# A change to a kernel

A Trainium2 kernel in raw Bass for eight cores. Each change is traced through the code before it is run; then its result is given, and at the end why.

## The inputs

From the reference program:

~~~python
D_MODEL = 1024
BATCH = 32
SEQ = 2048
DEPTH = 1
DEC_BATCH = 32
DEC_SEQ = 32
PAST_LEN = 4096
CHUNK = 64
D_MIX = D_MODEL
D_LRU = D_MIX // 2
D_CONV = D_MIX - D_LRU
LRU_HEADS = 8
LRU_HEAD_DIM = D_LRU // LRU_HEADS
LRU_CONV_W = 4
LRU_C = 8.0
CM_KERNEL = 31
D_FF = ((8 * D_MODEL // 3 + 127) // 128) * 128
N_MOD = 9
EPS = 1e-6
ADA_SCALE = 0.02
kernel_name = "hybrid_rglru_conformer_stream_step"
def setup_inputs(seed: int = 0) -> dict:
    key = jax.random.key(seed)
    ks = jax.random.split(key, 40)
    def nrm(k, shape, scale):
        return jax.random.normal(k, shape, jnp.float32) * scale
    def gain(k, shape):
        return 1.0 + 0.1 * jax.random.normal(k, shape, jnp.float32)
    u = jax.random.uniform(ks[21], (DEPTH, D_LRU), jnp.float32, minval=0.9, maxval=0.999)
    a_base = u ** (1.0 / LRU_C)
    lru_lambda = jnp.log(a_base) - jnp.log1p(-a_base)
    return {
        "x_prompt": nrm(ks[0], (BATCH, SEQ, D_MODEL), 1.0),
        "x_sample": nrm(ks[1], (DEC_BATCH, DEC_SEQ, D_MODEL), 1.0),
        "state_lru_h": nrm(ks[2], (DEPTH, DEC_BATCH, D_LRU), 0.5),
        "state_lru_conv": nrm(ks[3], (DEPTH, DEC_BATCH, LRU_CONV_W - 1, D_LRU), 1.0),
        "state_cm_conv": nrm(ks[4], (DEPTH, DEC_BATCH, CM_KERNEL - 1, D_CONV), 1.0),
        "c_prompt": nrm(ks[5], (BATCH, D_MODEL), 1.0),
        "c_sample": nrm(ks[6], (DEC_BATCH, D_MODEL), 1.0),
        "w_ada": nrm(ks[7], (DEPTH, D_MODEL, N_MOD * D_MODEL), ADA_SCALE),
        "b_ada": nrm(ks[8], (DEPTH, N_MOD * D_MODEL), 0.01),
        "ffn1_g": gain(ks[9], (DEPTH, D_MODEL)),
        "ffn1_wg": nrm(ks[10], (DEPTH, D_MODEL, D_FF), D_MODEL ** -0.5),
        "ffn1_wu": nrm(ks[11], (DEPTH, D_MODEL, D_FF), D_MODEL ** -0.5),
        "ffn1_wd": nrm(ks[12], (DEPTH, D_FF, D_MODEL), D_FF ** -0.5),
        "mix_g": gain(ks[13], (DEPTH, D_MODEL)),
        "w_in": nrm(ks[14], (DEPTH, D_MODEL, 2 * D_LRU + 2 * D_CONV), D_MODEL ** -0.5),
        "lru_conv_w": nrm(ks[15], (DEPTH, LRU_CONV_W, D_LRU), LRU_CONV_W ** -0.5),
        "lru_conv_b": nrm(ks[16], (DEPTH, D_LRU), 0.01),
        "lru_wa": nrm(ks[17], (DEPTH, LRU_HEADS, LRU_HEAD_DIM, LRU_HEAD_DIM), LRU_HEAD_DIM ** -0.5),
        "lru_ba": nrm(ks[18], (DEPTH, D_LRU), 0.01),
        "lru_wx": nrm(ks[19], (DEPTH, LRU_HEADS, LRU_HEAD_DIM, LRU_HEAD_DIM), LRU_HEAD_DIM ** -0.5),
        "lru_bx": nrm(ks[20], (DEPTH, D_LRU), 0.01),
        "lru_lambda": lru_lambda,
        "cm_dw_w": nrm(ks[22], (DEPTH, CM_KERNEL, D_CONV), CM_KERNEL ** -0.5),
        "cm_dw_b": nrm(ks[23], (DEPTH, D_CONV), 0.01),
        "cm_ln_g": gain(ks[24], (DEPTH, D_CONV)),
        "cm_ln_b": nrm(ks[25], (DEPTH, D_CONV), 0.01),
        "out_g_lru": gain(ks[26], (DEPTH, D_LRU)),
        "out_g_conv": gain(ks[27], (DEPTH, D_CONV)),
        "w_out": nrm(ks[28], (DEPTH, D_MIX, D_MODEL), D_MIX ** -0.5),
        "ffn2_g": gain(ks[29], (DEPTH, D_MODEL)),
        "ffn2_wg": nrm(ks[30], (DEPTH, D_MODEL, D_FF), D_MODEL ** -0.5),
        "ffn2_wu": nrm(ks[31], (DEPTH, D_MODEL, D_FF), D_MODEL ** -0.5),
        "ffn2_wd": nrm(ks[32], (DEPTH, D_FF, D_MODEL), D_FF ** -0.5),
        "final_g": gain(ks[33], (D_MODEL,)),
    }
~~~

## The kernel

This version passes the check below. Parts that the changes do not touch are left out, as marked.

~~~python
import contextlib
import numpy as np
import concourse.bass as bass
import concourse.mybir as mybir
from concourse.bass_utils import run_bass_kernel_spmd
F32 = mybir.dt.float32
BF16 = mybir.dt.bfloat16
AF = mybir.ActivationFunctionType
ALU = mybir.AluOpType
NCORES = 8
D = 1024
DFF = 2816
NJ = DFF // 128
DL = 512
SEQ = 2048
DSEQ = 32
NPT = 4 * SEQ
NST = 4 * DSEQ
NTOK = NPT + NST
NSEQ = 8
EPS = 1e-6
NT = 512
COLS = ([(0, 0, SEQ)] + [(4 + q, SEQ + DSEQ * q, SEQ + DSEQ * (q + 1)) for q in range(4)]
        + [(i, NST + SEQ * i, NST + SEQ * (i + 1)) for i in range(1, 4)])
SMALL = 4480
def _tiles(p):
    r = []
    c = 0
    for n in [(512, 256, 256, 384, 384, 384), (256, 512, 512, 512, 384)][p] + (512,) * 12:
        r.append((c, n))
        c += n
    return r
class Heap:
    @staticmethod
    def push(h, x):
        h.append(x)
        i = len(h) - 1
        while i and h[i] < h[(i - 1) >> 1]:
            p = (i - 1) >> 1
            h[i], h[p] = h[p], h[i]
            i = p
    @staticmethod
    def pop(h):
        last = h.pop()
        if not h:
            return last
        top = h[0]
        i, n = 0, len(h)
        while True:
            c = 2 * i + 1
            if c >= n:
                break
            if c + 1 < n and h[c + 1] < h[c]:
                c += 1
            if not h[c] < last:
                break
            h[i] = h[c]
            i = c
        h[i] = last
        return top
class _FakeIns:
    def then_inc(self, *a, **k):
        return self
class _FakeEng:
    def __init__(self):
        self.rec = []
    def __getattr__(self, name):
        def f(*a, **kw):
            self.rec.append((name, a, kw))
            return _FakeIns()
        return f
def _esz(ap):
    return 2 if ap.dtype == BF16 else 4
def _free(ap):
    n = 1
    for d in ap.shape[1:]:
        n *= int(d)
    return n
# ... lines 79 to 81 left out
    def __init__(self, pool):
        self.pool = pool
        self.b = None
        self.uses = 0
    def __getitem__(self, ix):
        if Bank.probe is not None:
            Bank.probe.add(self)
            return Bank.tensors[3][ix]
        return Bank.tensors[self.b][ix]
class Prog:
    ENGS = ('pe', 'act', 'dve', 'pool', 'sp')
    TBL = {AF.Sqrt: ('sqrt_and_others',), AF.Silu: ('silu_and_others',),
# ... lines 94 to 96 left out
    WINDOW = 900
    NSEM = {'sp': 64, 'pool': 24}
    def __init__(self, nc):
        self.nc = nc
        self.ops = []
        self.track = {}
        self.base = nc.sbuf_base + 31 & ~31
        self.banks = {}
        self.untracked = set()
        self.coll = None
        self.free = {'m': [3, 4, 5], 's': [6]}
    def sb(self, name, shape, dt, off):
        return self.nc.alloc_sbuf_tensor_at(name, list(shape), dt, offset=self.base + off)
    def bytes_of(self, ap):
# ... lines 111 to 130 left out
        free = dims[1:] or [(1, 1)]
# ... lines 132 to 144 left out
    def tokens(self, aps):
        d = {}
        for ap in aps:
            if ap.tensor.name not in self.untracked:
                toks, m = self.bytes_of(ap)
                for t in toks:
                    d[t] = d.get(t, 0) | m
        return d.items()
    @staticmethod
    def quad(p0, n):
        m = 0
        for q in range(p0 // 32, (p0 + n - 1) // 32 + 1):
            m |= 1 << q
        return m
    def add(self, eng, fn, grp=None, cost=None, lat=None, bat=None, dly=0.0, rd=(), wr=(), aft=()):
        if self.coll is not None:
            Bank.probe = set()
# ... lines 162 to 219 left out
        ops.append(dict(eng=eng, fn=fn, deps=deps, dma=dma, grp=grp, cost=cost or c, lat=lat or l, tbl=tbl, bat=bat, dly=dly))
        return idx
    def fits_banks(self, entry):
        need = [b.pool for b in entry[3] if b.b is None]
        return all(need.count(x) <= len(self.free[x]) for x in need)
    def put(self, entry):
        eng, fn, kw, bs = entry
        for b in bs:
            if b.b is None:
                b.b = self.free[b.pool].pop(0)
        self.add(eng, fn, **kw)
        for b in bs:
            b.uses -= 1
            if not b.uses:
                self.free[b.pool].append(b.b)
# ... lines 235 to 298 left out
        def ready(i):
            Heap.push(later[ops[i]['eng']], (rt[i], i))
# ... lines 301 to 303 left out
        left = n
# ... lines 305 to 377 left out
    def fits(o, tbl):
        return o['tbl'] is None or tbl in o['tbl']
    def emit(self, stack):
# ... lines 381 to 383 left out
        E = self.ENGS
# ... lines 385 to 451 left out
        esem = {e: stack.enter_context(nc.semaphore("s_" + e)) for e in E}
        dsem = {s: stack.enter_context(nc.semaphore("d_%s%d" % s)) for s in sorted(dcnt)}
        block = stack.enter_context(nc.Block())
        def run(en, eng):
            for i in self.order[en]:
                o = ops[i]
                for d in o['waits']:
                    p = ops[d]
                    if p['dma']:
                        eng.wait_ge(dsem[p['sem']], p['val'])
                    else:
                        eng.wait_ge(esem[p['eng']], p['val'])
                if o.get('load'):
                    eng.preload_act_table_set(o['load'])
                ins = o['fn'](eng)
                if o['dma']:
                    ins.then_inc(dsem[o['sem']], 16)
                elif o.get('used'):
                    ins.then_inc(esem[en], 1)
            if en == 'sp':
                for s, v in sorted(dcnt.items()):
                    eng.wait_ge(dsem[s], v)
        @block.tensor
        def _(e):
            run('pe', e)
        @block.scalar
        def _(e):
            run('act', e)
        @block.vector
        def _(e):
            run('dve', e)
        @block.gpsimd
        def _(e):
            run('pool', e)
        @block.sync
        def _(e):
            run('sp', e)
def build_program():
    nc = bass.Bass("TRN2", target_bir_lowering=False)
    S = Prog(nc)
    es = contextlib.ExitStack()
    def din(name, shape):
        a = nc.dram_tensor(name, list(shape), F32, kind="ExternalInput").ap()
        S.untracked.add(a.tensor.name)
        return a
    def dout(name, shape):
        a = nc.dram_tensor(name, list(shape), F32, kind="ExternalOutput").ap()
        S.untracked.add(a.tensor.name)
        return a
    def dint(name, shape, dt=F32):
        return nc.dram_tensor(name, list(shape), dt, kind="Internal").ap()
# ... lines 503 to 519 left out
    o_cm = dout("o_cm", [128, 4 * NSEQ * 30])
    def segs_of(c0, n):
        r = []
        c = c0
        while c < c0 + n:
            s, lo, hi = next(x for x in COLS if x[1] <= c < x[2])
            e = min(hi, c0 + n)
            r.append((s, c - c0, e - c, c - lo))
            c = e
        return r
    FA, FB = _tiles(0), _tiles(1)
    NF = len(FB)
    NA = len(FA)
    MIX = []
    home = []
    for t, (c0, n) in enumerate(FB):
        for i in range(0, n, 256):
            MIX.append((c0 + i, min(256, n - i)))
            home.append((t, i))
    x1d = dint("x1", [128, 8 * NTOK]).rearrange("p (k n) -> p k n", k=8)
    hmd = dint("hm", [128, 8 * NTOK], BF16).rearrange("p (k n) -> p k n", k=8)
    S.untracked |= {x1d.tensor.name, hmd.tensor.name}
    xdk = xd.rearrange("p (k n) -> p k n", k=8)
    ydk = yd.rearrange("p (k n) -> p k n", k=8)
    def blocks(name, c0, n):
        return [(name, b) for b in range(c0 // 128, (c0 + n) // 128)]
    wguB = dint("wguB", [NJ, 128, 2 * 8 * 128], BF16)
    wddB = dint("wddB", [8, 128, NJ * 128], BF16)
    winB = dint("winB", [16, 128, 8 * 128], BF16)
    woutB = dint("woutB", [128, 8 * D], BF16)
    cud = [dint("cu_%d" % s, [128, 4, 31 + (SEQ if s < 4 else DSEQ)], BF16) for s in range(NSEQ)]
    PS = [es.enter_context(nc.psum_tensor("ps%d" % i, [128, 512], F32)) for i in range(8)]
    for i in range(8):
        S.banks[PS[i].name] = i
    so = [0]
    def small(name, shape, dt):
        n = int(np.prod(shape[1:])) * (2 if dt == BF16 else 4)
        o = so[0]
        so[0] += (n + 31) & ~31
        assert so[0] <= SMALL, so[0]
        return S.sb(name, shape, dt, o)
    AB_A = small("AB_A", [128, 3, 8, NSEQ], F32)
    AB_B = small("AB_B", [128, 3, 8, NSEQ], F32)
    AB_G = small("AB_G", [128, 3, 8, NSEQ], F32)
# ... lines 564 to 573 left out
    LCH = small("LCH", [128, 4, 16], F32)
# ... lines 575 to 581 left out
    class Lay:
        def __init__(self, off):
            self.off = off
        def __call__(self, name, shape, dt):
            n = int(np.prod(shape[1:])) * (2 if dt == BF16 else 4)
            o = self.off
            self.off += (n + 63) & ~63
            assert S.base + W0 + self.off <= nc.sbuf_usable_end, (name, self.off)
            return S.sb(name, shape, dt, W0 + o)
    def kn(ap, n):
        return ap.rearrange("p (k n) -> p k n", n=n)
    def mod_kind(kk, slab, bank, aft=()):
        k3, role = kk // 3, kk % 3
        W, K = (512, 8) if kk < 3 else (128, 4)
# ... lines 596 to 602 left out
                def mm(e, g=g, sl=sl, k0=k0):
                    for c in range(W // 128):
                        ch = g * (W // 128) + c
                        for k in range(K):
                            r = e.matmul(PS[bank][:, ch * 8:ch * 8 + 8], lhsT=sl[:, k, c * 128:(c + 1) * 128],
                                         rhs=cT[:, k0 + k, :], start=(k0 + k == 0), stop=(k0 + k == 7))
                    return r
                S.add('pe', mm)
        src = PS[bank][:, 0:64].rearrange("p (k s) -> p k s", s=8)
        bias = badT[:, kk * 8:kk * 8 + 8].unsqueeze(2).to_broadcast([128, 8, 8])
# ... lines 613 to 620 left out
    def rstd(out, ps, n):
        bid[0] += 1
        b = bid[0]
        S.add('act', lambda e: e.activation(out=out, in_=ps() if callable(ps) else ps, func=AF.Ln, scale=1.0 / n, bias=epsc[:, 0:1]), bat=b)
        S.add('act', lambda e: e.activation(out=out, in_=out, func=AF.Exp, scale=-0.5), bat=b)
    def hprime(out, x, rs, k3, k, segs):
        for (s, o, n, _) in segs:
            S.add('dve', lambda e, s=s, o=o, n=n: e.scalar_tensor_tensor(
                out=out[:, o:o + n], in0=x[:, o:o + n], scalar=AB_A[:, k3, k, s:s + 1], in1=rs[:, o:o + n],
                op0=ALU.mult, op1=ALU.mult))
        for (s, o, n, _) in segs:
            S.add('dve', lambda e, s=s, o=o, n=n: e.tensor_scalar(
                out=out[:, o:o + n], in0=out[:, o:o + n], scalar1=AB_B[:, k3, k, s:s + 1], scalar2=None, op0=ALU.add))
    def resid(x, ps, k3, k, segs):
        for (s, o, n, _) in segs:
            S.add('dve', lambda e, s=s, o=o, n=n: e.scalar_tensor_tensor(
                out=x[:, o:o + n], in0=(ps() if callable(ps) else ps)[:, o:o + n], scalar=AB_G[:, k3, k, s:s + 1], in1=x[:, o:o + n],
                op0=ALU.mult, op1=ALU.add))
    def mmg(out, pairs, start=True, stop=True):
        def f(e):
            o = out() if callable(out) else out
            for i, (l, r) in enumerate(pairs):
                x = e.matmul(o, lhsT=l, rhs=r, start=start and i == 0, stop=stop and i == len(pairs) - 1)
            return x
        S.add('pe', f)
    LA = Lay(0)
# ... lines 647 to 651 left out
    XO = LA.off
    XA = [LA("XA%d" % i, [128, 8, NT], F32) for i in range(2)]
# ... lines 654 to 657 left out
    SQ = W0 + LA.off - 2048 - 3072
# ... lines 659 to 661 left out
    XU = W0 + XO + 16384 + 8192
    XB = S.sb("XB", [128, 8, 256], F32, XU - 8192)
    XC = S.sb("XC", [128, 8, 256], F32, XU)
# ... lines 665 to 671 left out
    CMH = S.sb("CMH", [128, 4, 120], F32, stg)
    CMB = S.sb("CMB", [128, 4, 4, 31], BF16, stg + 1920)
    CMZ = S.sb("CMZ", [128, 4, 31], BF16, stg + 1920 + 1024)
    def xbuf(t):
        return (XA[0], XB, XC)[t] if t < 3 else XA[(t + 1) % 2]
    def hbuf(t):
        return (hT1, hTs, hTr)[t] if t < 3 else hT1
    def rsof(t):
        return rsB if t == 2 else rs1
    def loadx(t):
        c0, n = FA[t]
        for q in range(4):
            S.add('sp', lambda e, q=q: e.dma_start(out=xbuf(t)[:, 2 * q:2 * q + 2, 0:n], in_=xdk[:, 2 * q:2 * q + 2, c0:c0 + n]))
    def sumsq(x, k, n, bank, acc, tmp, hi, lo):
        q = tmp[k % len(tmp)] if k else acc
        S.add('act', lambda e: e.activation(out=q[:, 0:n], in_=x, func=AF.Square))
        if k:
            S.add('dve', lambda e: e.tensor_tensor(out=acc[:, 0:n], in0=acc[:, 0:n], in1=q[:, 0:n], op=ALU.add))
        if k == 7:
            twosum(acc[:, 0:n], hi[:, 0:n], lo[:, 0:n], lambda: bank[:, 0:n])
    def twosum(acc, hi, lo, out):
        S.add('dve', lambda e: e.tensor_copy(out=hi, in_=acc))
        S.add('dve', lambda e: e.tensor_tensor(out=lo, in0=acc, in1=hi, op=ALU.subtract))
        mmg(out, [(ones[:], hi), (ones[:], lo)])
    def stats1(t):
        n = FA[t][1]
        for k in range(8):
            if t == 2:
                sumsq(XC[:, k, :], k, n, PS[6], rsB, [tqB], hiB, loB)
            else:
                sumsq(xbuf(t)[:, k, 0:n], k, n, PS[6], rs1, tq0 if t == 0 else tq1, sq1[2], sq1[1])
        rstd(rsof(t)[:, 0:n], PS[6][:, 0:n], D)
    def hp1(t):
        h = hbuf(t)
        for k in range(8):
            hprime(h[:, k], xbuf(t)[:, k], rsof(t), 0, k, segs_of(*FA[t]))
    def hm1(t):
        c0, n = FA[t]
        rstd(rs1[:, 0:n], PS[7][:, 0:n], D)
        for k in range(8):
            st = sq1[k % 3]
            hprime(st, xbuf(t)[:, k], rs1, 1, k, segs_of(c0, n))
            S.add('sp', lambda e, k=k, st=st: e.dma_start(out=hmd[:, k, c0:c0 + n], in_=st[:, 0:n]),
                  wr=blocks('hm', c0, n), grp=('hm', t))
    nb = [0]
    def bank1():
        nb[0] += 1
        return PS[nb[0] % 5]
    def gu1(t, j, h, a):
        nt = FA[t][1]
        pg, pu = bank1(), bank1()
        if t == 0 and j < 2:
            return [(pg, pu)]
        mmg(pg[:, 0:nt], [(Wgu[:, j, 0, k, :], h[:, k, 0:nt]) for k in range(8)])
        mmg(pu[:, 0:nt], [(Wgu[:, j, 1, k, :], h[:, k, 0:nt]) for k in range(8)])
        glu1(t, j, pg, pu, a)
    def glu1(t, j, pg, pu, a):
        nt = FA[t][1]
        sj = sg1[j % 2]
        S.add('act', lambda e: e.activation(out=sj[:, 0:nt], in_=pg[:, 0:nt], func=AF.Silu))
        S.add('dve', lambda e: e.tensor_tensor(out=a, in0=pu[:, 0:nt], in1=sj[:, 0:nt], op=ALU.mult))
    def down1(t, m, a, p=None):
        c0, nt = FA[t]
        X = xbuf(t)
        p = p or bank1()
        mmg(p[:, 0:nt], [(Wd[:, m, j, :], a(j)) for j in range(11)], True, False)
        mmg(p[:, 0:nt], [(Wd[:, m, j, :], a(j)) for j in range(11, NJ)], False, True)
        resid(X[:, m], p, 0, m, segs_of(c0, nt))
        sumsq(X[:, m, 0:nt], m, nt, PS[7], rs1, tq1, sq1[2], sq1[1])
        if m % 4 == 3:
            S.add('sp', lambda e: e.dma_start(out=x1d[:, m - 3:m + 1, c0:c0 + nt], in_=X[:, m - 3:m + 1, 0:nt]),
                  wr=blocks('x1', c0, nt), grp=('x1', t))
    def aT(t):
        nt = FA[t][1]
        return lambda j: aT1[:, j, 0:nt]
    def wguload(g):
        S.add('pool', lambda e: e.dma_start(out=Wgu[:, 2 * g:2 * g + 2],
                                            in_=wgu[0][g].rearrange("p (j u k n) -> p j u k n", j=2, u=2, k=8)))
# ... lines 750 to 799 left out
    for t in range(2, NA):
        c0, nt = FA[t]
        for kk in kinds.get(t, ()):
            mod_kind(kk, slab1, 5)
        if t == 4:
            S.add('sp', lambda e: e.dma_start(out=V5T[:], in_=v5d.rearrange("p (c v) -> p c v", c=4)))
            S.add('sp', lambda e: e.dma_start(out=LCH[:], in_=lchd.rearrange("p (c v) -> p c v", c=4)))
            for a in range(2):
                S.add('dve', lambda e, a=a: e.tensor_scalar(out=der[:, :, a], in0=V5T[:, :, 5 + a], scalar1=0.5, scalar2=None, op0=ALU.mult))
            S.add('act', lambda e: e.activation(out=der[:, :, 2], in_=V5T[:, :, 7], func=AF.Exp, scale=-1.0), bat='d')
            S.add('act', lambda e: e.activation(out=der[:, :, 2], in_=der[:, :, 2], func=AF.Ln, bias=epsc[:, 1:2]), bat='d')
            S.add('dve', lambda e: e.tensor_scalar(out=der[:, :, 3], in0=der[:, :, 2], scalar1=-4.0, scalar2=None, op0=ALU.mult))
            S.add('dve', lambda e: e.tensor_scalar(out=der[:, :, 2], in0=der[:, :, 2], scalar1=-8.0, scalar2=None, op0=ALU.mult))
        if t == NA - 1:
            S.add('sp', lambda e: e.dma_start(out=CMH[:], in_=cmhd.rearrange("p (c v) -> p c v", c=4)))
            S.add('pool', lambda e: e.memset(CMZ[:], 0.0))
            S.add('pool', lambda e: e.memset(CMB[:], 0.0))
            S.add('pool', lambda e: e.tensor_scalar(
                out=CMB[:, :, :, 1:31], in0=CMH[:].rearrange("p c (q v) -> p c q v", q=4), scalar1=2.0, scalar2=0.0,
                op0=ALU.mult, op1=ALU.add))
            for s in range(4):
                S.add('sp', lambda e, s=s: e.dma_start(out=cud[s][:, :, 0:31], in_=CMZ[:]))
                S.add('sp', lambda e, s=s: e.dma_start(out=cud[4 + s][:, :, 0:31], in_=CMB[:, :, s, :]))
        for j in range(NJ):
            if j == 2:
                hm1(t - 1 if t > 2 else 0)
            if j == 3 and t + 1 < NA:
                loadx(t + 1)
            if j == 12 and t + 1 < NA:
                stats1(t + 1)
            gu1(t, j, hbuf(t), aT1[:, j, 0:nt])
            if j % 6 == 5 and casts:
                o, i = casts.pop()
                S.add('pool', lambda e, o=o, i=i: e.dma_start(out=o, in_=i), aft=(len(S.ops) - 1,))
        if t + 1 < NA:
# ... lines 835 to 840 left out
    S.coll = None
    assert not casts, len(casts)
    LB = Lay(0)
# ... lines 844 to 846 left out
    MN = 256
    hTm = [LB("hTm%d" % i, [128, 8, MN], BF16) for i in range(2)]
    lx = LB("LX", [128, 4, 272], F32)
    BA = LB("BA", [128, 4, MN], F32)
    YL = LB("YL", [128, 4, MN], BF16)
    TR = LB("TR", [128, 4, MN], F32)
    TI = LB("TI", [128, 4, MN], F32)
    GL = LB("GL", [128, 4, MN], F32)
    U = LB("U", [128, 4, MN], BF16)
    tC = LB("tC", [128, 2, MN], F32)
    fb = LB("fb", [128, 2, MN], F32)
    stk = [LB("stk%d" % i, [128, 4, MN + 28], BF16) for i in range(2)]
    V = LB("V", [128, 4, MN], F32)
    assert LB.off <= 90112, LB.off
    fa = LB("fa", [128, 2, MN], F32)
    RS = [LB("RS%d" % i, [128, MN], F32) for i in range(3)]
    MT = LB("MT", [128, 8, MN], BF16)
    hb = [MT[:, 4 + i] for i in range(2)]
    CMO = [LB("CMO%d" % i, [128, 4, 30], F32) for i in range(2)]
    LHO = LB("LHO", [128, 4, 8], F32)
    Wout = LB("Wout", [128, 8, D], BF16)
    NGU, NDN = 6, 3
# ... lines 869 to 872 left out
    X2 = [LB("X2_%d" % i, [128, 8, NT], F32) for i in range(2)]
# ... lines 874 to 883 left out
    S.coll = tail
    for h in range(2):
        S.add('sp', lambda e, h=h: e.dma_start(out=Wout[:, 4 * h:4 * h + 4, :], in_=kn(woutB[:, h * 4096:(h + 1) * 4096], D)))
    S.coll = None
    def vs(c, i):
        return V5T[:, c, i:i + 1]
    nf = [0]
    kc = [0]
    Bank.tensors = PS
    def bankm():
        return Bank('m')
    def bankf():
        nf[0] += 1
        return PS[(0, 1, 2, 7)[nf[0] % 4]]
    def pair(p, nt):
        return p[:].rearrange("p (c n) -> p c n", c=2)[:, :, 0:nt]
    def mixer(i):
        c0, nt = MIX[i]
        t, off = home[i]
        segs = segs_of(c0, nt)
        hm = hTm[i % 2]
        lo = []
        w = 0
        for (s, o, n, b) in segs:
            lo.append(w)
            w += 3 + n
        pl = MIX[i - 1][1] if i else 0
        A = S.coll = []
        S.add('sp', lambda e: e.dma_start(out=hm[:, :, 0:nt], in_=hmd[:, :, c0:c0 + nt]), rd=blocks('hm', c0, nt))
        def ends(s, o, n, b):
            return s >= 4 or b + n == SEQ
        def zmm(p, m, col):
            mmg(lambda: p[:, col:col + nt], [(Win[:, m, k, :], hm[:, k, 0:nt]) for k in range(8)])
        def fold(q, out):
            S.add('dve', lambda e: e.tensor_tensor(out=fb[:, :, 0:nt], in0=q[:, 0:2, 0:nt], in1=q[:, 2:4, 0:nt], op=ALU.add))
            S.add('dve', lambda e: e.tensor_tensor(out=out[:, 0:nt], in0=fb[:, 0, 0:nt], in1=fb[:, 1, 0:nt], op=ALU.add))
        def foldsq(V, out):
            for z, T in ((0, fa), (2, fb)):
                S.add('act', lambda e, z=z, T=T: e.activation(out=T[:, :, 0:nt], in_=V[:, z:z + 2, 0:nt], func=AF.Square))
            S.add('dve', lambda e: e.tensor_tensor(out=fa[:, :, 0:nt], in0=fa[:, :, 0:nt], in1=fb[:, :, 0:nt], op=ALU.add))
            S.add('dve', lambda e: e.tensor_tensor(out=out[:, 0:nt], in0=fa[:, 0, 0:nt], in1=fa[:, 1, 0:nt], op=ALU.add))
        La = S.coll = []
        for (s, o, n, b), w in zip(segs, lo):
            if s >= 4:
                S.add('pool', lambda e, w=w, q=s - 4: e.tensor_copy(out=lx[:, :, w:w + 3], in_=LCH[:, :, 3 * q:3 * q + 3]))
            elif b == 0:
                S.add('pool', lambda e, w=w: e.memset(lx[:, :, w:w + 3], 0.0))
            else:
                S.add('pool', lambda e, w=w: e.tensor_copy(out=lx[:, :, w:w + 3], in_=lx[:, :, pl:pl + 3]))
        for h in range(2):
            p = bankm()
            for c in (2 * h, 2 * h + 1):
                zmm(p, c, 256 * (c % 2))
            for (s, o, n, b), w in zip(segs, lo):
                S.add('act', lambda e, p=p, h=h, o=o, n=n, w=w: e.activation(
                    out=lx[:, 2 * h:2 * h + 2, w + 3:w + 3 + n], in_=pair(p, nt)[:, :, o:o + n], func=AF.Copy))
            for c in (2 * h, 2 * h + 1):
                runs = [(BA[:, c, o:o + n], [lx[:, c, w + k:w + k + n] for k in range(4)]) for (s, o, n, b), w in zip(segs[:1], lo)]
                if len(segs) > 1:
                    o, w = segs[1][1], lo[1]
                    runs.append((BA[:, c, o:o + NST].rearrange("p (q n) -> p q n", q=4),
                                 [lx[:, c, w:w + 4 * 35].rearrange("p (q n) -> p q n", q=4)[:, :, k:k + DSEQ] for k in range(4)]))
                for y, xk in runs:
                    S.add('dve', lambda e, c=c, y=y, xk=xk: e.tensor_scalar(
                        out=y, in0=xk[0], scalar1=vs(c, 0), scalar2=vs(c, 4), op0=ALU.mult, op1=ALU.add))
                    for k in range(1, 4):
                        S.add('dve', lambda e, c=c, y=y, xk=xk, k=k: e.scalar_tensor_tensor(
                            out=y, in0=xk[k], scalar=vs(c, k), in1=y, op0=ALU.mult, op1=ALU.add))
            S.add('act', lambda e, h=h: e.activation(out=YL[:, 2 * h:2 * h + 2, 0:nt], in_=BA[:, 2 * h:2 * h + 2, 0:nt], func=AF.Copy))
            for a, T in ((0, TR), (1, TI)):
                p = bankm()
                for c in (2 * h, 2 * h + 1):
                    mmg(lambda p=p, c=c: p[:, 256 * (c % 2):256 * (c % 2) + nt], [(Wab[:, a, c, :], YL[:, c, 0:nt])])
                for c in (2 * h, 2 * h + 1):
                    S.add('act', lambda e, p=p, a=a, c=c, T=T: e.activation(
                        out=T[:, c, 0:nt], in_=p[:, 256 * (c % 2):256 * (c % 2) + nt], func=AF.Tanh, scale=0.5, bias=der[:, c, a:a + 1]))
            S.add('dve', lambda e, h=h: e.scalar_tensor_tensor(
# ... lines 961 to 966 left out
        Lb = S.coll = []
# ... lines 968 to 1003 left out
        for c in range(4):
            S.add('dve', lambda e, c=c: e.scalar_tensor_tensor(
                out=MT[:, c, 0:nt], in0=GL[:, c, 0:nt], scalar=vs(c, 42), in1=RS[0][:, 0:nt], op0=ALU.mult, op1=ALU.mult))
        S.coll = A
        for h in range(2):
            pa, pv = bankm(), bankm()
            for c in (2 * h, 2 * h + 1):
                zmm(pa, 12 + c, 256 * (c % 2))
            for c in (2 * h, 2 * h + 1):
                zmm(pv, 8 + c, 256 * (c % 2))
            S.add('act', lambda e, pa=pa: e.activation(out=tC[:, :, 0:nt], in_=pair(pa, nt), func=AF.Tanh, scale=0.5))
            S.add('dve', lambda e, h=h, pv=pv: e.scalar_tensor_tensor(
                out=U[:, 2 * h:2 * h + 2, 0:nt], in0=tC[:, :, 0:nt], scalar=1.0, in1=pair(pv, nt), op0=ALU.add, op1=ALU.mult))
            for (s, o, n, b) in segs:
                S.add('sp', lambda e, h=h, s=s, o=o, n=n, b=b: e.dma_start(
                    out=cud[s][:, 2 * h:2 * h + 2, 31 + b:31 + b + n], in_=U[:, 2 * h:2 * h + 2, o:o + n]))
                if ends(s, o, n, b):
                    S.add('dve', lambda e, h=h, pv=pv, s=s, o=o, n=n: e.scalar_tensor_tensor(
                        out=CMO[s % 2][:, 2 * h:2 * h + 2, :], in0=tC[:, :, o + n - 30:o + n], scalar=1.0,
                        in1=pair(pv, nt)[:, :, o + n - 30:o + n], op0=ALU.add, op1=ALU.mult))
                    S.add('dve', lambda e, h=h, s=s: e.tensor_scalar(
                        out=CMO[s % 2][:, 2 * h:2 * h + 2, :], in0=CMO[s % 2][:, 2 * h:2 * h + 2, :], scalar1=0.5, scalar2=None, op0=ALU.mult))
                    S.add('sp', lambda e, h=h, s=s: e.dma_start(
                        out=o_cm.rearrange("p (c v) -> p c v", c=4)[:, 2 * h:2 * h + 2, 30 * s:30 * s + 30],
                        in_=CMO[s % 2][:, 2 * h:2 * h + 2, :]))
        Cb = S.coll = []
        for c in range(4):
            if len(segs) > 1 or c % 2 == 0:
                p = bankm()
            for gi, (sg, col) in enumerate([(segs, 256 * (c % 2))] if len(segs) == 1 else [(segs[:1], 0), (segs[1:], 256)]):
                sk = stk[kc[0] % 2]
                kc[0] += 1
                cw = [o - sg[0][1] + 28 * j for j, (s, o, n, b) in enumerate(sg)]
                tot = cw[-1] + sg[-1][2]
                for r in range(4):
                    for (s, o, n, b), w in zip(sg, cw):
                        S.add('sp', lambda e, c=c, r=r, s=s, n=n, b=b, w=w, sk=sk: e.dma_start(
                            out=sk[32 * r:32 * r + 32, :, w:w + n + 28],
                            in_=cud[s].rearrange("(q h) c l -> h q c l", q=4)[:, :, c, b + r:b + r + n + 28]), grp=('k', i, c, gi))
                def conv(e, c=c, p=p, col=col, sk=sk, tot=tot):
                    for m in range(8):
                        for q in range(4):
                            x = e.matmul(p[32 * q:32 * q + 32, col:col + tot], lhsT=Dst[:, 4 * c + q, m, :],
                                         rhs=sk[:, q, 4 * m:4 * m + tot], start=(m == 0), stop=(m == 7))
                    return x
                S.add('pe', conv)
                for (s, o, n, b), w in zip(sg, cw):
                    S.add('act', lambda e, c=c, p=p, col=col, o=o, n=n, w=w: e.activation(
                        out=V[:, c, o:o + n], in_=p[:, col + w:col + w + n], func=AF.Identity, scale=0.5, bias=vs(c, 39)))
        z2 = Bank('s')
        fold(V, hb[0])
        foldsq(V, hb[1])
        mmg(lambda: z2[:, 0:nt], [(ones[:], hb[0][:, 0:nt])])
        mmg(lambda: z2[:, 256:256 + nt], [(ones[:], hb[1][:, 0:nt])])
        S.add('act', lambda e: e.activation(out=RS[1][:, 0:nt], in_=z2[:, 0:nt], func=AF.Copy, scale=1.0 / DL))
        S.add('dve', lambda e: e.tensor_tensor(out=RS[2][:, 0:nt], in0=RS[1][:, 0:nt], in1=RS[1][:, 0:nt], op=ALU.mult))
        S.add('dve', lambda e: e.scalar_tensor_tensor(out=RS[2][:, 0:nt], in0=z2[:, 256:256 + nt], scalar=1.0 / DL,
                                                      in1=RS[2][:, 0:nt], op0=ALU.mult, op1=ALU.subtract))
        rstd(RS[2][:, 0:nt], RS[2][:, 0:nt], 1)
        def bc(x):
            return x[:, 0:nt].unsqueeze(1).to_broadcast([128, 4, nt])
        S.add('pool', lambda e: e.tensor_tensor(out=V[:, :, 0:nt], in0=V[:, :, 0:nt], in1=bc(RS[1]), op=ALU.subtract))
        S.add('dve', lambda e: e.tensor_tensor(out=V[:, :, 0:nt], in0=V[:, :, 0:nt], in1=bc(RS[2]), op=ALU.mult))
        for c in range(4):
            S.add('act', lambda e, c=c: e.activation(out=V[:, c, 0:nt], in_=V[:, c, 0:nt], func=AF.Silu, scale=vs(c, 40), bias=vs(c, 41)))
        z3 = Bank('s')
        foldsq(V, hb[0])
        mmg(lambda: z3[:, 0:nt], [(ones[:], hb[0][:, 0:nt])])
        rstd(RS[1][:, 0:nt], lambda: z3[:, 0:nt], DL)
        for c in range(4):
            S.add('dve', lambda e, c=c: e.scalar_tensor_tensor(
                out=MT[:, 4 + c, 0:nt], in0=V[:, c, 0:nt], scalar=vs(c, 43), in1=RS[1][:, 0:nt], op0=ALU.mult, op1=ALU.mult))
        E = S.coll = []
        S.add('sp', lambda e: e.dma_start(out=X2[t % 2][:, :, off:off + nt], in_=x1d[:, :, c0:c0 + nt]), rd=blocks('x1', c0, nt))
        X = X2[t % 2]
        z4 = Bank('s')
        for h in range(4):
            p = bankm()
            for m in (2 * h, 2 * h + 1):
                mmg(lambda p=p, m=m: p[:, 256 * (m % 2):256 * (m % 2) + nt],
                    [(Wout[:, k, m * 128:(m + 1) * 128], MT[:, k, 0:nt]) for k in range(8)])
            for m in (2 * h, 2 * h + 1):
                resid(X[:, m, off:off + nt], lambda p=p, m=m: p[:, 256 * (m % 2):256 * (m % 2) + nt], 1, m, segs)
            q = fb if h else fa
            S.add('act', lambda e, h=h, q=q: e.activation(out=q[:, :, 0:nt], in_=X[:, 2 * h:2 * h + 2, off:off + nt], func=AF.Square))
            if h:
                S.add('dve', lambda e: e.tensor_tensor(out=fa[:, :, 0:nt], in0=fa[:, :, 0:nt], in1=fb[:, :, 0:nt], op=ALU.add))
        S.add('dve', lambda e: e.tensor_tensor(out=rsX[:, off:off + nt], in0=fa[:, 0, 0:nt], in1=fa[:, 1, 0:nt], op=ALU.add))
        twosum(rsX[:, off:off + nt], hb[0][:, 0:nt], hb[1][:, 0:nt], lambda: z4[:, 0:nt])
        rstd(rsX[:, off:off + nt], lambda: z4[:, 0:nt], D)
        S.coll = None
        return A, La, Lb, Cb, E
    fdone = [0]
    class Step:
        def __init__(self, lists):
            self.lists = [x for x in lists if x]
            self.at = [0] * len(self.lists)
            self.n = sum(map(len, self.lists))
        def step(self):
            c = [(self.at[k] / len(x), k) for k, x in enumerate(self.lists)
                 if self.at[k] < len(x) and S.fits_banks(x[self.at[k]])]
            if not c:
                return False
            k = min(c)[1]
            S.put(self.lists[k][self.at[k]])
            self.at[k] += 1
            return True
        def left(self):
            return self.n - sum(self.at)
    def hp2(t, off, n):
        S.coll = r = []
        for k in range(8):
            hprime(hT2[:, k, off:off + n], X2[t % 2][:, k, off:off + n], rsX[:, off:off + n], 2, k, segs_of(FB[t][0] + off, n))
        S.coll = None
        return r
    ng = [0]
    nd = [0]
    def ffn2(t):
        c0, nt = FB[t]
        segs = segs_of(c0, nt)
        X = X2[t % 2]
        S.coll = r = []
        for j in range(NJ):
            pp = []
            for u in range(2):
                w = rgu[ng[0] % NGU]
                ng[0] += 1
                S.add('sp', lambda e, j=j, u=u, w=w: e.dma_start(out=w[:], in_=kn(wguB[j][:, u * 1024:(u + 1) * 1024], 128)))
                p = bankf()
                pp.append(p)
                mmg(p[:, 0:nt], [(w[:, k, :], hT2[:, k, 0:nt]) for k in range(8)])
            sj = sg2[j % 2]
            S.add('act', lambda e, p=pp[0], sj=sj: e.activation(out=sj[:, 0:nt], in_=p[:, 0:nt], func=AF.Silu))
            S.add('dve', lambda e, j=j, p=pp[1], sj=sj: e.tensor_tensor(
                out=aT2[:, j, 0:nt], in0=p[:, 0:nt], in1=sj[:, 0:nt], op=ALU.mult))
        S.coll = r2 = []
        zz = Bank('s')
        for m in range(8):
            p = bankf()
            for h in range(2):
                w = rdn[nd[0] % NDN]
                nd[0] += 1
                S.add('sp', lambda e, m=m, h=h, w=w: e.dma_start(out=w[:], in_=kn(wddB[m][:, h * 1408:(h + 1) * 1408], 128)))
                mmg(p[:, 0:nt], [(w[:, j, :], aT2[:, 11 * h + j, 0:nt]) for j in range(11)], h == 0, h == 1)
            resid(X[:, m], p, 2, m, segs)
            sumsq(X[:, m, 0:nt], m, nt, zz, rsY, tq2, sq2[0], sq2[1])
        rstd(rsY[:, 0:nt], lambda: zz[:, 0:nt], D)
        for m in range(8):
            S.add('dve', lambda e, m=m: e.scalar_tensor_tensor(
                out=X[:, m, 0:nt], in0=X[:, m, 0:nt], scalar=fgT[:, m:m + 1], in1=rsY[:, 0:nt], op0=ALU.mult, op1=ALU.mult))
            if m % 4 == 3:
                S.add('sp', lambda e, m=m: e.dma_start(out=ydk[:, m - 3:m + 1, c0:c0 + nt],
                                                       in_=X[:, m - 3:m + 1, 0:nt]))
        S.coll = None
        return r, r2
    mixes = [[i for i in range(len(MIX)) if home[i][0] == t] for t in range(NF)]
    mp = [mixer(i) for i in range(len(MIX))] + [((), (), (), (), ())]
    mx = []
    for i in range(len(MIX)):
        A1, La1 = mp[i + 1][0], mp[i + 1][1]
        Lb, Cb, E = mp[i][2:]
        mx.append(([Step([Lb, Cb, A1]), Step([E, La1])], home[i][0], home[i][1], MIX[i][1]))
    front = [Step([mp[0][0], mp[0][1]])]
    mdone = [0]
    pend = []
    def mstep():
        g = mx[mdone[0]]
        q = front[0] if front else g[0][0] if g[0][0].left() else g[0][1]
        if q is g[0][1] and fdone[0] < g[1] - 1:
            return False
        if not q.step():
            return False
        if front and not front[0].left():
            front.pop()
        if not g[0][1].left():
            mdone[0] += 1
            pend.append(hp2(*g[1:]))
        return True
    def mpos():
        if mdone[0] == len(mx):
            return mdone[0]
        a, b = mx[mdone[0]][0]
        return mdone[0] + 1 - (a.left() + b.left()) / (a.n + b.n)
    KNOT = 0.15
    X0 = [FB[t][1] for t in range(NF)]
# ... lines 1189 to 1195 left out
    def target(x):
        for (xa, ma), (xb, mb) in zip(knots, knots[1:]):
            if x <= xb:
                return ma + (mb - ma) * (x - xa) / (xb - xa)
        return len(mx)
    def follow(ops, xa, xb):
        for i, o in enumerate(ops):
            x = xa + (xb - xa) * i / len(ops)
            while mdone[0] < len(mx) and mpos() < target(x):
                if not mstep():
                    break
            while not S.fits_banks(o):
                assert mstep()
            S.put(o)
    n0 = sum(q.n for g in mx[:len(mixes[0])] for q in g[0]) + front[0].n
    it = 0
    k = 0
    while mdone[0] < len(mixes[0]):
        assert mstep()
        k += 1
        while it < len(tail) and it * n0 < 3 * k * len(tail) and S.fits_banks(tail[it]):
            S.put(tail[it])
            it += 1
    for o in tail[it:]:
        S.put(o)
    for t in range(NF):
        r, r2 = ffn2(t)
        for h in pend:
            for o in h:
                S.put(o)
        pend.clear()
        xa = sum(X0[:t])
        xb = xa + X0[t]
# ... lines 1229 to 1236 left out
        fdone[0] = t + 1
# ... lines 1238 to 1243 left out
    def gu(g, u):
        a = np.stack([f(g)[0].reshape(8, 128, NJ, 128), f(u)[0].reshape(8, 128, NJ, 128)])
        return np.ascontiguousarray(
            a.reshape(2, 8, 128, NJ // 2, 2, 128).transpose(3, 2, 4, 0, 1, 5)).reshape(NJ // 2, 128, 4096)
    def down(w):
        return np.ascontiguousarray(f(w)[0].reshape(NJ, 128, 4, 2, 128).transpose(2, 1, 3, 0, 4)).reshape(4, 128, 2 * NJ * 128)
    def chan(a):
        r = a.shape[0]
        return np.ascontiguousarray(a.reshape(r, 4, 128).transpose(2, 1, 0)).reshape(128, 4 * r)
# ... lines 1253 to 1301 left out
def kernel(**inputs):
# ... lines 1303 to 1305 left out
    R = res.results
    def back(r, name, n):
        return r[name].reshape(128, 4, NSEQ, n).transpose(2, 3, 1, 0).reshape(NSEQ, n, DL)
# ... lines 1309 to 1321 left out
~~~

## The check

Each version is built for the chip and then run in the instruction-level simulator with its race detector on. The run must end, and the outputs must be finite and agree with the reference within bounds. A version can fail by a data race, a semaphore race, a deadlock, NaN or inf, wrong values, a read of memory that it has not written, or a refusal by the build. The simulator fills memory that was never written with NaN and refuses most reads of bytes that still belong to an earlier tile.

## Change 1, to the kernel above

~~~diff
--- before.py
+++ after.py
@@ -547,7 +547,8 @@
     wddB = dint("wddB", [8, 128, NJ * 128], BF16)
     winB = dint("winB", [16, 128, 8 * 128], BF16)
     woutB = dint("woutB", [128, 8 * D], BF16)
-    cud = [dint("cu_%d" % s, [128, 4, 31 + (SEQ if s < 4 else DSEQ)], BF16) for s in range(NSEQ)]
+    cud = [dint("cu_%d" % s, [128, 4, 31 + SEQ], BF16) for s in range(4)]
+    cus = dint("cu_s", [128, 4, 4 * 63], BF16)
     PS = [es.enter_context(nc.psum_tensor("ps%d" % i, [128, 512], F32)) for i in range(8)]
     for i in range(8):
         S.banks[PS[i].name] = i
@@ -819,7 +820,7 @@
                 op0=ALU.mult, op1=ALU.add))
             for s in range(4):
                 S.add('sp', lambda e, s=s: e.dma_start(out=cud[s][:, :, 0:31], in_=CMZ[:]))
-                S.add('sp', lambda e, s=s: e.dma_start(out=cud[4 + s][:, :, 0:31], in_=CMB[:, :, s, :]))
+                S.add('sp', lambda e, s=s: e.dma_start(out=cus[:, s].rearrange("p (q l) -> p q l", q=4)[:, :, 0:31], in_=CMB[:, s]))
         for j in range(NJ):
             if j == 2:
                 hm1(t - 1 if t > 2 else 0)
@@ -902,6 +903,8 @@
         t, off = home[i]
         segs = segs_of(c0, nt)
         hm = hTm[i % 2]
+        sample = segs[0][0] >= 4
+        assert sample or len(segs) == 1
         lo = []
         w = 0
         for (s, o, n, b) in segs:
@@ -938,11 +941,10 @@
                 S.add('act', lambda e, p=p, h=h, o=o, n=n, w=w: e.activation(
                     out=lx[:, 2 * h:2 * h + 2, w + 3:w + 3 + n], in_=pair(p, nt)[:, :, o:o + n], func=AF.Copy))
             for c in (2 * h, 2 * h + 1):
-                runs = [(BA[:, c, o:o + n], [lx[:, c, w + k:w + k + n] for k in range(4)]) for (s, o, n, b), w in zip(segs[:1], lo)]
-                if len(segs) > 1:
-                    o, w = segs[1][1], lo[1]
-                    runs.append((BA[:, c, o:o + NST].rearrange("p (q n) -> p q n", q=4),
-                                 [lx[:, c, w:w + 4 * 35].rearrange("p (q n) -> p q n", q=4)[:, :, k:k + DSEQ] for k in range(4)]))
+                runs = [(BA[:, c, 0:nt], [lx[:, c, k:k + nt] for k in range(4)])]
+                if sample:
+                    runs = [(BA[:, c, 0:nt].rearrange("p (q n) -> p q n", q=4),
+                             [lx[:, c, 0:4 * 35].rearrange("p (q n) -> p q n", q=4)[:, :, k:k + DSEQ] for k in range(4)])]
                 for y, xk in runs:
                     S.add('dve', lambda e, c=c, y=y, xk=xk: e.tensor_scalar(
                         out=y, in0=xk[0], scalar1=vs(c, 0), scalar2=vs(c, 4), op0=ALU.mult, op1=ALU.add))
@@ -1014,28 +1016,47 @@
             S.add('act', lambda e, pa=pa: e.activation(out=tC[:, :, 0:nt], in_=pair(pa, nt), func=AF.Tanh, scale=0.5))
             S.add('dve', lambda e, h=h, pv=pv: e.scalar_tensor_tensor(
                 out=U[:, 2 * h:2 * h + 2, 0:nt], in0=tC[:, :, 0:nt], scalar=1.0, in1=pair(pv, nt), op0=ALU.add, op1=ALU.mult))
-            for (s, o, n, b) in segs:
-                S.add('sp', lambda e, h=h, s=s, o=o, n=n, b=b: e.dma_start(
-                    out=cud[s][:, 2 * h:2 * h + 2, 31 + b:31 + b + n], in_=U[:, 2 * h:2 * h + 2, o:o + n]))
-                if ends(s, o, n, b):
-                    S.add('dve', lambda e, h=h, pv=pv, s=s, o=o, n=n: e.scalar_tensor_tensor(
-                        out=CMO[s % 2][:, 2 * h:2 * h + 2, :], in0=tC[:, :, o + n - 30:o + n], scalar=1.0,
-                        in1=pair(pv, nt)[:, :, o + n - 30:o + n], op0=ALU.add, op1=ALU.mult))
-                    S.add('dve', lambda e, h=h, s=s: e.tensor_scalar(
-                        out=CMO[s % 2][:, 2 * h:2 * h + 2, :], in0=CMO[s % 2][:, 2 * h:2 * h + 2, :], scalar1=0.5, scalar2=None, op0=ALU.mult))
-                    S.add('sp', lambda e, h=h, s=s: e.dma_start(
-                        out=o_cm.rearrange("p (c v) -> p c v", c=4)[:, 2 * h:2 * h + 2, 30 * s:30 * s + 30],
-                        in_=CMO[s % 2][:, 2 * h:2 * h + 2, :]))
+            if sample:
+                def q4(x, lo, hi):
+                    return x.rearrange("p c (q n) -> p c q n", q=4)[:, :, :, lo:hi]
+                for c in (2 * h, 2 * h + 1):
+                    S.add('sp', lambda e, c=c: e.dma_start(out=cus[:, c].rearrange("p (q l) -> p q l", q=4)[:, :, 31:63],
+                                                           in_=U[:, c, 0:nt].rearrange("p (q n) -> p q n", q=4)), grp=('cus', i))
+                S.add('dve', lambda e, h=h, pv=pv: e.scalar_tensor_tensor(
+                    out=q4(tC[:, :, 128:248], 0, 30), in0=q4(tC[:, :, 0:nt], 2, 32), scalar=1.0, in1=q4(pair(pv, nt), 2, 32),
+                    op0=ALU.add, op1=ALU.mult))
+                S.add('dve', lambda e: e.tensor_scalar(out=tC[:, :, 128:248], in0=tC[:, :, 128:248], scalar1=0.5, scalar2=None, op0=ALU.mult))
+                S.add('sp', lambda e, h=h: e.dma_start(
+                    out=o_cm.rearrange("p (c v) -> p c v", c=4)[:, 2 * h:2 * h + 2, 120:240], in_=tC[:, :, 128:248]))
+            else:
+                for (s, o, n, b) in segs:
+                    S.add('sp', lambda e, h=h, s=s, o=o, n=n, b=b: e.dma_start(
+                        out=cud[s][:, 2 * h:2 * h + 2, 31 + b:31 + b + n], in_=U[:, 2 * h:2 * h + 2, o:o + n]))
+                    if ends(s, o, n, b):
+                        S.add('dve', lambda e, h=h, pv=pv, s=s, o=o, n=n: e.scalar_tensor_tensor(
+                            out=CMO[s % 2][:, 2 * h:2 * h + 2, :], in0=tC[:, :, o + n - 30:o + n], scalar=1.0,
+                            in1=pair(pv, nt)[:, :, o + n - 30:o + n], op0=ALU.add, op1=ALU.mult))
+                        S.add('dve', lambda e, h=h, s=s: e.tensor_scalar(
+                            out=CMO[s % 2][:, 2 * h:2 * h + 2, :], in0=CMO[s % 2][:, 2 * h:2 * h + 2, :], scalar1=0.5, scalar2=None, op0=ALU.mult))
+                        S.add('sp', lambda e, h=h, s=s: e.dma_start(
+                            out=o_cm.rearrange("p (c v) -> p c v", c=4)[:, 2 * h:2 * h + 2, 30 * s:30 * s + 30],
+                            in_=CMO[s % 2][:, 2 * h:2 * h + 2, :]))
         Cb = S.coll = []
         for c in range(4):
-            if len(segs) > 1 or c % 2 == 0:
+            if c % 2 == 0:
                 p = bankm()
-            for gi, (sg, col) in enumerate([(segs, 256 * (c % 2))] if len(segs) == 1 else [(segs[:1], 0), (segs[1:], 256)]):
+            for gi, (sg, col) in enumerate([(segs, 256 * (c % 2))]):
                 sk = stk[kc[0] % 2]
                 kc[0] += 1
                 cw = [o - sg[0][1] + 28 * j for j, (s, o, n, b) in enumerate(sg)]
                 tot = cw[-1] + sg[-1][2]
                 for r in range(4):
+                    if sample:
+                        for q in range(4):
+                            S.add('sp', lambda e, c=c, r=r, q=q, sk=sk: e.dma_start(
+                                out=sk[32 * r:32 * r + 32, q, 0:240].rearrange("h (s l) -> h s l", s=4),
+                                in_=cus[32 * q:32 * q + 32, c].rearrange("h (s l) -> h s l", s=4)[:, :, r:r + 60]), grp=('k', i, c, gi))
+                        continue
                     for (s, o, n, b), w in zip(sg, cw):
                         S.add('sp', lambda e, c=c, r=r, s=s, n=n, b=b, w=w, sk=sk: e.dma_start(
                             out=sk[32 * r:32 * r + 32, :, w:w + n + 28],
@@ -1047,6 +1068,11 @@
                                          rhs=sk[:, q, 4 * m:4 * m + tot], start=(m == 0), stop=(m == 7))
                     return x
                 S.add('pe', conv)
+                if sample:
+                    S.add('act', lambda e, c=c, p=p, col=col: e.activation(
+                        out=V[:, c, 0:nt].rearrange("p (q n) -> p q n", q=4),
+                        in_=p[:, col:col + 240].rearrange("p (q n) -> p q n", q=4)[:, :, 0:32], func=AF.Identity, scale=0.5, bias=vs(c, 39)))
+                    continue
                 for (s, o, n, b), w in zip(sg, cw):
                     S.add('act', lambda e, c=c, p=p, col=col, o=o, n=n, w=w: e.activation(
                         out=V[:, c, o:o + n], in_=p[:, col + w:col + w + n], func=AF.Identity, scale=0.5, bias=vs(c, 39)))
@@ -1073,8 +1099,9 @@
         for c in range(4):
             S.add('dve', lambda e, c=c: e.scalar_tensor_tensor(
                 out=MT[:, 4 + c, 0:nt], in0=V[:, c, 0:nt], scalar=vs(c, 43), in1=RS[1][:, 0:nt], op0=ALU.mult, op1=ALU.mult))
+        XL = S.coll = []
+        S.add('sp', lambda e: e.dma_start(out=X2[t % 2][:, :, off:off + nt], in_=x1d[:, :, c0:c0 + nt]), rd=blocks('x1', c0, nt))
         E = S.coll = []
-        S.add('sp', lambda e: e.dma_start(out=X2[t % 2][:, :, off:off + nt], in_=x1d[:, :, c0:c0 + nt]), rd=blocks('x1', c0, nt))
         X = X2[t % 2]
         z4 = Bank('s')
         for h in range(4):
@@ -1092,7 +1119,7 @@
         twosum(rsX[:, off:off + nt], hb[0][:, 0:nt], hb[1][:, 0:nt], lambda: z4[:, 0:nt])
         rstd(rsX[:, off:off + nt], lambda: z4[:, 0:nt], D)
         S.coll = None
-        return A, La, Lb, Cb, E
+        return A, La, Lb, Cb, E, XL
     fdone = [0]
     class Step:
         def __init__(self, lists):
@@ -1157,17 +1184,19 @@
         S.coll = None
         return r, r2
     mixes = [[i for i in range(len(MIX)) if home[i][0] == t] for t in range(NF)]
-    mp = [mixer(i) for i in range(len(MIX))] + [((), (), (), (), ())]
+    mp = [mixer(i) for i in range(len(MIX))] + [((), (), (), (), (), ())]
     mx = []
     for i in range(len(MIX)):
         A1, La1 = mp[i + 1][0], mp[i + 1][1]
-        Lb, Cb, E = mp[i][2:]
-        mx.append(([Step([Lb, Cb, A1]), Step([E, La1])], home[i][0], home[i][1], MIX[i][1]))
+        Lb, Cb, E, XL = mp[i][2:]
+        mx.append(([Step([Lb, Cb, A1]), Step([E, La1])], home[i][0], home[i][1], MIX[i][1], XL))
     front = [Step([mp[0][0], mp[0][1]])]
     mdone = [0]
     pend = []
     def mstep():
         g = mx[mdone[0]]
+        if g[4] and fdone[0] >= g[1] - 1:
+            S.put(g[4].pop())
         q = front[0] if front else g[0][0] if g[0][0].left() else g[0][1]
         if q is g[0][1] and fdone[0] < g[1] - 1:
             return False
@@ -1177,7 +1206,7 @@
             front.pop()
         if not g[0][1].left():
             mdone[0] += 1
-            pend.append(hp2(*g[1:]))
+            pend.append(hp2(*g[1:4]))
         return True
     def mpos():
         if mdone[0] == len(mx):
~~~

### Trace

1. The hunks in order.
 - DRAM: `cud` shrinks to four prompt buffers; `cus` [128, 4, 252] bf16 is new.
 - History fill: the `CMB` store moves to `cus[:, s]`.
 - Mixer head: `sample` and an assert.
 - LRU conv: `runs` is rebuilt over `BA` and `lx`.
 - U branch, for each h: two `cus` stores in group `('cus', i)`, a `scalar_tensor_tensor` over `tC` and bank `pv`, a `tensor_scalar` and one `o_cm` store for samples. Prompts keep `CMO`.
 - Cb: one bank per two channels for samples, 16 `sk` loads per channel from `cus`, one strided activation into `V`.
 - The X2 load leaves `E` for a new list `XL`, put by `mstep` under `fdone[0] >= g[1] - 1`. The tuples grow and `hp2(*g[1:4])` follows.

2. Does the assert hold? FB starts 256, 512, 512, 512, 384, so tile 4 covers 1792..2176. Its mixes are (1792, 256) and (2048, 128). The second holds exactly samples 4 to 7. Later mixes start at 2176 in steps of 256, and 2048 is a multiple of 256. Every mix except index 8 has one prompt segment, so the assert passes.

3. LRU conv. For samples lo = 0, 35, 70, 105. The activation writes `lx` at w+3..w+35 and the pool copy at w..w+3, so 0:140 is written. View q=4 with k:k+32 reads up to 35 in each block. `BA[:, c, 0:128]` is fully covered. For prompts o = 0 and w = 0, so the operands are unchanged.

4. `cus` contents. In `cus[:, s]` the index s is now the channel block. `CMB[:, s]` is [128, 4, 31], with sample as its second dimension, and lands at 63q..63q+31. The U store fills 63q+31..63q+63 from `U[:, c, 32q:32q+32]`. Both come before Cb: the history is added in the first phase, and A of mixer 8 is in the Step before its own Cb. The name is not in `untracked`; `bytes_of` is partly left out, so its treatment of this shape is not judged.

5. `sk` loads. For r=0 the slice is 0:60, and for r=3 it is 3:63, the end of a 63-element row. The destination `sk[32r:32r+32, q, 0:240]` has sample pitch 60, equal to the old cw = 0, 60, 120, 180. tot = 180+32 = 212. At m=7 the matmul reads 28:240, all written. Four r by four q give 16 loads. Partitions are taken from dimension 0 only.

6. Conv bank. c=0 writes columns 0:212, c=1 writes 256:468. The activation slices 256:496, inside 512, and its 0:32 subviews end at 468. Each column set finishes its eight m before the next conv starts, so the later `start=True` cannot cut an open sum. Input is [4, 32] at pitch 60 and output 128 contiguous columns.

7. The sample output. `tC` is [128, 2, 256]. The source columns are 32q+2..32q+32, the destination 128+30q..128+30q+30, so they do not overlap. `o_cm` columns 120:240 of each channel are 30·4..30·8, the right place. The next tanh of this mixer, for h = 1, writes only 0:128.

8. Is the new `scalar_tensor_tensor` encodable? Work out its free dimensions.
 - out: [2 step 256][4 step 30][30 step 1]. The last two merge into 120, giving two dimensions.
 - in0, `q4(tC[:, :, 0:nt], 2, 32)`: [2 step 256][4 step 32][30 step 1]. 30 differs from 32, so the inner pair does not merge. 4·32 = 128 differs from 256, so the outer pair does not merge either. Three dimensions remain.
 - in1, `q4(pair(pv, nt), 2, 32)`: the same, three dimensions, in PSUM.
 The instruction also carries `scalar=1.0` and two ops.

9. Room for that form. The Trainium skill (DVE scalar operands) says the layout with three 3-D patterns, used for tensor_tensor, has no immediates, and its architecture page gives 64-byte instructions. With a 4-byte address and three 16-bit step and count pairs, one 3-D pattern is 16 bytes and three are 48. Opcode, semaphore fields, types and op use the rest. A form with a scalar as well must shorten its patterns, and three 2-D patterns of 12 bytes make 36. The byte sizes are inferred, not stated. Every other printed `scalar_tensor_tensor` has at most two free dimensions: `tC[:, :, o + n - 30:o + n]` has [2][30], the LRU run [4][32]. The printed op with three unmergeable ones is a `tensor_scalar` on pool, which has only two patterns. in0 and in1 therefore most likely do not fit, and the build has to refuse them.

10. `XL` for later tiles. X2[t % 2] was last used by ffn2(t-2), after which `fdone[0]` is t-1. The new guard is the old one, and it fires in or before the mstep that starts `E`, so the load precedes its readers.

11. `XL` for mix 0. The guard is 0 >= -1, so the load is put in the very first `mstep`, before `tail[0]`. Before, it was the first entry of `E`, behind the front Step and `Step([Lb, Cb, A1])`. The pacing `it * n0 < 3 * k * len(tail)` empties `tail` after about a third of n0, when banks permit. Does X2[0] share bytes with what `tail` still uses?

12. Sizes. The last tile is t = 17 and `xbuf(17)` is XA[(18) % 2] = XA[0]. From the printed indexing, Wgu is 22·2·8·128·2 = 90112 bytes (the bound in `assert LB.off <= 90112`), Wd 45056, aT1 22528. On the LB side, Wout ends no earlier than about 72576 even without the unseen resident weights; with Win, Wab and Dst (43008) it ends near 115584. Six rgu and three rdn then reach about 136320, before X2. Wherever X2[0] falls from there, aT1 or XA[0] is likely beneath it. The offsets and the contents of `tail` are in left-out lines, so this stays probable rather than shown.

13. Consequence if they overlap. The tracker orders by add order, so the tail's down projection of tile 17 would run after the load and use overwritten aT1 or XA[0]. No race would be reported.

14. Remaining places. `mp` gets a sixth empty tuple and `mp[i][2:]` unpacks four. `g[4].pop()` empties a one-element list. `hp2(*g[1:4])` passes t, off, n. The `CMO` path is intact for prompts, and `cud[s]` is indexed only with s < 4 in the printed lines.

15. Weighing. The `cus` path, the conv and the strided activation close by number. Two faults stand. The `scalar_tensor_tensor` with three unmergeable free dimensions is independent of any schedule and would be met while building. The early X2[0] load would show only when the program is run. The forecast is a refusal by the build, with a fault from the early load as the runner-up if that operand form is accepted.

Verdict before the run: the build refuses it (chance of passing: 17 in 100).

### Result

The version was refused by the build.

~~~text
AssertionError: scalar_tensor_tensor: in0 lowers to [[512, 128], [256, 2], [32, 4], [1, 30]], which has 3 free dimensions of more than one element; the compiler back end takes at most two besides the partition dimension (contiguous dimensions merge: slice or rearrange the operand so that they do, or issue one scalar_tensor_tensor per outer index) (the compiler back end: "ScalarTensorTensor instruction requires 2D or 3D inputs")
  line 480, in emit: @block.vector
  line 482, in _: run('dve', e)
  line 466, in run: ins = o['fn'](eng)
  line 1025, in <lambda>: S.add('dve', lambda e, h=h, pv=pv: e.scalar_tensor_tensor(
~~~

## Trying a fix

Step 8 found it: `in0` of the sample `scalar_tensor_tensor` keeps `[256, 2], [32, 4], [1, 30]`, three free dimensions where two are allowed; `in1` has the same shape. A repair must drop the channel dimension: one instruction per channel. Steps 11 to 13's early `XL` load is likely a second fault.

~~~diff
--- before.py
+++ after.py
@@ -1023,7 +1023,8 @@
                     S.add('sp', lambda e, c=c: e.dma_start(out=cus[:, c].rearrange("p (q l) -> p q l", q=4)[:, :, 31:63],
                                                            in_=U[:, c, 0:nt].rearrange("p (q n) -> p q n", q=4)), grp=('cus', i))
-                S.add('dve', lambda e, h=h, pv=pv: e.scalar_tensor_tensor(
-                    out=q4(tC[:, :, 128:248], 0, 30), in0=q4(tC[:, :, 0:nt], 2, 32), scalar=1.0, in1=q4(pair(pv, nt), 2, 32),
-                    op0=ALU.add, op1=ALU.mult))
+                for z in range(2):
+                    S.add('dve', lambda e, z=z, pv=pv: e.scalar_tensor_tensor(
+                        out=q4(tC[:, :, 128:248], 0, 30)[:, z], in0=q4(tC[:, :, 0:nt], 2, 32)[:, z], scalar=1.0,
+                        in1=q4(pair(pv, nt), 2, 32)[:, z], op0=ALU.add, op1=ALU.mult))
                 S.add('dve', lambda e: e.tensor_scalar(out=tC[:, :, 128:248], in0=tC[:, :, 128:248], scalar1=0.5, scalar2=None, op0=ALU.mult))
                 S.add('sp', lambda e, h=h: e.dma_start(
@@ -1196,5 +1197,5 @@
     def mstep():
         g = mx[mdone[0]]
-        if g[4] and fdone[0] >= g[1] - 1:
+        if g[4] and fdone[0] >= g[1] - 1 and (mdone[0] or not g[0][0].left()):
             S.put(g[4].pop())
         q = front[0] if front else g[0][0] if g[0][0].left() else g[0][1]
~~~

Each instruction now has 4 by 30 on both inputs and 120 contiguous outputs, so the refusal goes. Mix 0's load returns to just before `E`, its place in the passing kernel, after `tail` has likely been put; later mixes keep the early load. The count grows by two vector instructions. What remains open is how the left-out `bytes_of` and the group handling treat `cus` and `('cus', i)`; most of the remaining risk lies there. Chance of passing: 74 in 100.

The patched version passed the check.

The run confirms that one `scalar_tensor_tensor` per channel is accepted; the check passes, though not on a chip. The patch cures the fault and keeps the batching over samples. The text before the run says that a repair must drop the channel dimension; that is too strict, since one instruction per sample would also leave two free dimensions, channels and 30 columns. Its second hunk rests on a guess at left-out offsets and `tail`; no run tested it alone, so the early load is not proven a fault. That hunk gives up the early `X2` load for mix 0.

## Why change 1 failed

The deciding rule comes from the message: a `scalar_tensor_tensor` takes at most two free dimensions of more than one element besides the partition dimension, counted after contiguous ones merge. Before the change these lines were protected by the loop over `segs`: each `CMO` instruction handled one sequence, so its operands had only channels and 30 columns.

On a chip. The build refuses this version, so no program exists and nothing reaches a chip.

The trace in hindsight. The forecast of a refusal was right, and step 8 decided it. Step 9 reached the limit of two by inferred byte sizes, a guess it marked; the message confirms the limit but not that layout. Step 9 is false in "The printed op with three unmergeable ones is a `tensor_scalar` on pool": the `CMB` output has steps 124, 31, 1, and 4·31 = 124, so it merges to [16][30]; `CMH` is wholly contiguous. Step 4 puts `A` of mixer 8 "in the Step before its own Cb"; `Step([E, La1])` of mix 7 lies between them, so it is two Steps earlier, and the order that the step needs still holds. Steps 11 to 13 name a second fault, the early `XL` load, resting on left-out offsets and `tail`. The patched version delays that load for mix 0. The build stopped first, so whether the early load did harm was not run.

To carry over. When a change adds a dimension to the operands of a `scalar_tensor_tensor`, lower each operand to steps and counts, merge contiguous pairs, and check that at most two free dimensions remain.
